# A change to a kernel

A Trainium2 kernel in Tile. Each change is traced through the code before it is run; then its result is given, and at the end why.

## The inputs

From the reference program:

~~~python
D_MODEL = 1024
BATCH = 1
SEQ = 512
DEPTH = 1
N_MOD = 6
EPS = 1e-6
GM_CHUNK = 128
GM_HEAD = 128
GM_GROUPS = D_MODEL // GM_HEAD
GM_WIDTH = GM_GROUPS * GM_HEAD
SSM_INNER = 2 * D_MODEL
SSM_HEAD_DIM = 64
SSM_HEADS = SSM_INNER // SSM_HEAD_DIM
SSM_GROUPS = 8
SSM_STATE = 128
SSM_CONV = 4
SSM_CHUNK = 128
CONV_DIM = SSM_INNER + 2 * SSM_GROUPS * SSM_STATE
D_FF = 4 * D_MODEL
IN_SIZES = (GM_WIDTH, GM_WIDTH, SSM_INNER, CONV_DIM, SSM_HEADS, D_MODEL, D_MODEL)
IN_WIDTH = sum(IN_SIZES)
kernel_name = 'hybrid_sgu_ssd_block'
_drawn_inputs = setup_inputs
def setup_inputs(seed: int = 0) -> dict:
    key = jax.random.key(seed)
    ks = jax.random.split(key, 22)
    f = jnp.float32
    L = DEPTH
    def nrm(k, shape, fan_in):
        return jax.random.normal(k, shape, f) * (fan_in ** -0.5)
    x = jax.random.normal(ks[0], (BATCH, SEQ, D_MODEL), f)
    c = jax.random.normal(ks[1], (BATCH, D_MODEL), f)
    w_mod = 0.5 * nrm(ks[2], (L, D_MODEL, N_MOD * D_MODEL), D_MODEL)
    b_mod = 0.01 * jax.random.normal(ks[3], (L, N_MOD * D_MODEL), f)
    w_in = nrm(ks[4], (L, D_MODEL, IN_WIDTH), D_MODEL)
    gm_norm_w = 1.0 + 0.05 * jax.random.normal(ks[5], (L, GM_WIDTH), f)
    gm_ws = nrm(ks[6], (L, GM_GROUPS, GM_CHUNK, GM_CHUNK), GM_CHUNK)
    gm_bs = 1.0 + 0.1 * jax.random.normal(ks[7], (L, GM_GROUPS, GM_CHUNK), f)
    conv_w = nrm(ks[8], (L, SSM_CONV, CONV_DIM), SSM_CONV)
    conv_b = 0.01 * jax.random.normal(ks[9], (L, CONV_DIM), f)
    dt0 = jnp.exp(jax.random.uniform(ks[10], (L, SSM_HEADS), f,
                                     minval=math.log(1e-3), maxval=math.log(1e-1)))
    dt_bias = dt0 + jnp.log(-jnp.expm1(-dt0))
    a_log = jnp.log(jax.random.uniform(ks[11], (L, SSM_HEADS), f, minval=1.0, maxval=16.0))
    d_skip = 1.0 + 0.1 * jax.random.normal(ks[12], (L, SSM_HEADS), f)
    ssm_norm_w = 1.0 + 0.05 * jax.random.normal(ks[13], (L, SSM_INNER), f)
    w_branch_gm = nrm(ks[14], (L, GM_WIDTH, D_MODEL), GM_WIDTH)
    w_branch_ssm = nrm(ks[15], (L, SSM_INNER, D_MODEL), SSM_INNER)
    w_out = nrm(ks[16], (L, D_MODEL, D_MODEL), D_MODEL)
    w_ff1 = nrm(ks[17], (L, D_MODEL, D_FF), D_MODEL)
    w_ff2 = nrm(ks[18], (L, D_FF, D_MODEL), D_FF)
    final_norm_w = 1.0 + 0.05 * jax.random.normal(ks[19], (D_MODEL,), f)
    return {'x': x, 'c': c, 'w_mod': w_mod, 'b_mod': b_mod, 'w_in': w_in,
            'gm_norm_w': gm_norm_w, 'gm_ws': gm_ws, 'gm_bs': gm_bs,
            'conv_w': conv_w, 'conv_b': conv_b, 'dt_bias': dt_bias, 'a_log': a_log,
            'd_skip': d_skip, 'ssm_norm_w': ssm_norm_w, 'w_branch_gm': w_branch_gm,
            'w_branch_ssm': w_branch_ssm, 'w_out': w_out, 'w_ff1': w_ff1,
            'w_ff2': w_ff2, 'final_norm_w': final_norm_w}
def setup_inputs(seed=0):
    import zlib
    import numpy as np
    out = dict(_drawn_inputs(seed))
    spreads = {}
    factors = {'b_mod': 3.513,
     'gm_norm_w': 23.216,
     'gm_bs': 4.868,
     'conv_b': 8.0,
     'd_skip': 6.935,
     'ssm_norm_w': 6.747}
    for name, (base, spread) in spreads.items():
        noise = np.random.default_rng([zlib.crc32(name.encode()), seed]).standard_normal(out[name].shape)
        drawn = base * np.exp(spread * noise) if base else spread * noise
        out[name] = jnp.asarray(drawn.astype(out[name].dtype))
    for name, factor in factors.items():
        out[name] = (out[name] * factor).astype(out[name].dtype)
    return out
~~~

## The kernel

This version passes the check below. Parts that the changes do not touch are left out, as marked.

~~~python
from contextlib import ExitStack
import concourse.bass as bass
import concourse.tile as tile
from concourse import mybir
from concourse.masks import make_identity
from concourse._compat import with_exitstack
F32 = mybir.dt.float32
F32R = mybir.dt.float32r
AF = mybir.ActivationFunctionType
ALU = mybir.AluOpType
PSUM = bass.MemoryType.PSUM
DRAM = bass.MemoryType.DRAM
P = 128
S = 512
D = 1024
NT = S // P
KB = D // P
DFF = 4096
EPS = 1e-6
NH = 32
# ... lines 21 to 33 stand in the diff
    drm = ctx.enter_context(tc.tile_pool(name="drm", bufs=1, space=DRAM))
    uid = [0]
    def nm(s):
        uid[0] += 1
        return f"{s}_{uid[0]}"
    def const(shape, name, dt=F32):
        return cst.tile(shape, dt, tag=name, name=name)
    def blk(name, dt=F32, n=512):
        return big.tile([P, n], dt, tag="b", name=nm(name), bufs=NB)
    def small(name, n):
        return big.tile([P, n], F32, tag="sm", name=nm(name), bufs=16)
    def wide(name):
        return big.tile([P, 1024], F32, tag="cr", name=nm(name), bufs=4)
    def rawt(name):
        return big.tile([P, 2048], F32, tag="raw", name=nm(name), bufs=3)
    def whl():
        H = big.tile([P, 1024], F32R, tag="wH", name=nm("wH"), bufs=4)
        L = big.tile([P, 1024], F32R, tag="wL", name=nm("wL"), bufs=4)
        return H, L
    def mm_bank():
        return psp.tile([P, 512], F32, tag="mm", name=nm("mm"), bufs=5)
    def sx_bank():
        return psp.tile([P, 512], F32, tag="sx", name=nm("sx"), bufs=3)
    def mul(o, a, b):
        dve.tensor_tensor(o, in0=a, in1=b, op=ALU.mult)
    def add(o, a, b):
        dve.tensor_tensor(o, in0=a, in1=b, op=ALU.add)
    def stt(o, a, s, b, op0, op1):
        dve.scalar_tensor_tensor(o, in0=a, scalar=s, in1=b, op0=op0, op1=op1)
    def low(L, src, H, eng=None):
        (eng or dve).tensor_tensor(L, in0=src, in1=H.bitcast(F32), op=ALU.subtract)
    def split(src, name):
        H, L = blk(name + "H", F32R), blk(name + "L", F32R)
# ... lines 67 to 85 stand in the diff
        wpos[key] = len(wreq)
# ... lines 87 to 92 stand in the diff
        for v in views:
            n = v.shape[1]
            sp.dma_start(rv[:, :, o:o + n], v.rearrange("(k p) n -> p k n", p=P))
            o += n
        Hs, Ls = [], []
# ... lines 98 to 104 stand in the diff
    def weight(key):
        i = wpos[key]
        while wnext[0] < min(len(wreq), i + 1 + AHEAD):
            emit_w(wnext[0])
            wnext[0] += 1
        Hs, Ls, h = wdone.pop(key)
        def get(k, a, b):
# ... lines 112 to 122 stand in the diff
    W = w_in[0]
    for h in range(2):
        want(("v1", h), [W[h * 512:(h + 1) * 512, OV + 512:OV + 1024]], (4, 512))
# ... lines 126 to 133 left out
    for g in range(8):
        want(("bc", g), [W[:, OB + g * P:OB + (g + 1) * P], W[:, OC + g * P:OC + (g + 1) * P]], (8, 256))
        want(("xs", g), [W[:, OX + g * 256:OX + (g + 1) * 256]], (8, 256))
        want(("z", g), [W[:, OZ + g * 256:OZ + (g + 1) * 256]], (8, 256))
# ... lines 138 to 144 stand in the diff
            want(("wo", n, h), [w_out[0][h * 512:(h + 1) * 512, n * 512:(n + 1) * 512]], (4, 512))
    for f in range(2):
        for j in range(8):
            c0 = f * 2048 + j * 256
# ... lines 149 to 151 left out
                r0 = f * 2048 + q * 512
                want(("f2", f, n, q), [w_ff2[0][r0:r0 + 512, n * 512:(n + 1) * 512]], (4, 512))
    crow = const([KB, P], "crow")
# ... lines 155 to 185 stand in the diff
    pool.affine_select(out=sel, in_=ones, compare_op=ALU.is_ge, fill=0.0, base=-(P - 1),
# ... lines 187 to 202 stand in the diff
        r2 = small("rstd", 1)
# ... lines 204 to 211 stand in the diff
            sqacc(accs[:, i:i + 1], p)
# ... lines 213 to 305 stand in the diff
        act.activation(vt[t][0], vps[t], AF.Gelu_apprx_tanh)
    uT = [None] * 8
    for j in range(3):
        uT[5 + j] = blk("u")
        act.activation(uT[5 + j], ups[j], AF.Gelu_apprx_tanh)
    vps = [mm_bank() for _ in range(NT)]
    for h in range(2):
        w = weight(("v1", h))
        for k in range(4):
            wh, wl = w(k, 0, 512)
            kk = 4 * h + k
# ... lines 317 to 320 left out
        vt[t][1] = blk("v")
# ... lines 322 to 327 left out
    later(0, v_norm)
    tick()
    cols = const([P, 96], "cols")
    wcol = const([P, P], "wcol")
# ... lines 332 to 393 stand in the diff
        later(3 + i // 2, lambda g=g: spatial(g))
    for j in range(3):
        w = weight(("u", j))
        for b in range(2):
# ... lines 398 to 402 left out
            else:
                dve.tensor_scalar(dtr, in0=ps[0:NH, :], scalar1=dtb, scalar2=None, op0=ALU.add)
            tick()
    cumd = drm.tile([NH, S], F32, name="cumd")
    ecumd = drm.tile([NH, S], F32, name="ecumd")
# ... lines 408 to 417 stand in the diff
        dve.reciprocal(q, q)
        s = blk("s")[0:NH]
        mul(s, e, q)
        mul(q, s, s)
# ... lines 422 to 432 left out
        cum = blk("cum")[0:NH]
        dve.tensor_tensor_scan(cum, keep, s, 0.0, ALU.mult, ALU.add)
        act.activation(e, cum, AF.Exp)
        sp.dma_start(cumd, cum)
        sp.dma_start(ecumd, e)
# ... lines 438 to 452 stand in the diff
            act.activation(elast, lv, AF.Exp)
        later(5, to_tok)
        later(6, lasts)
    later(1, dt_phase)
# ... lines 457 to 478 left out
        act.activation(o, ps, AF.Identity, bias=cols[:, 64 + ch:65 + ch], scale=wcol[:, 96 + ch:97 + ch])
# ... lines 480 to 484 left out
    yb = []
# ... lines 486 to 507 left out
    def ssd_group(g):
        dec, ecum = decay.pop(g)
        st_ = {}
# ... lines 511 to 524 stand in the diff
                mul(v, ps.unsqueeze(1).broadcast_to([P, 2, S]), v)
        def x_tok(b):
            h0 = 4 * g + 2 * b
# ... lines 528 to 534 stand in the diff
            pool.tensor_tensor(xw.rearrange("p (n h d) -> p n h d", n=3, h=2),
                               in0=xd[:, 0:384].rearrange("p (n h d) -> p n h d", n=3, h=2),
                               in1=wend[:, 0:3, h0:h0 + 2].unsqueeze(3).broadcast_to([P, 3, 2, 64]), op=ALU.mult)
            st_["xd", b], st_["xw", b] = xd, xw
        def states(b):
# ... lines 540 to 546 stand in the diff
            for n in (1, 2):
                for j in range(2):
                    o = n * P + j * 64
                    stt(st[:, o:o + 64], st[:, o - P:o - P + 64], elast[:, n, h0 + j:h0 + j + 1], us[:, o:o + 64],
                        ALU.mult, ALU.add)
            st_["s", b] = st
        def intra(b):
# ... lines 554 to 560 stand in the diff
            k = 2 * g + b
            stt(y, y, dcol[:, k:k + 1], ia, ALU.mult, ALU.add)
# ... lines 563 to 569 stand in the diff
            pool.tensor_tensor(y[:, P:], in0=y[:, P:], in1=e[:, P:], op=ALU.add)
            mul(y, y, st_["z", b])
            sq = st_["z", b]
            act.activation(sq, y, AF.Square)
            if b:
                pool.tensor_tensor(sq, in0=sq, in1=st_["z", 0], op=ALU.add)
                st_["q"] = split(sq, "sq")
# ... lines 577 to 584 stand in the diff
            for b in range(2):
                y = st_["x", b]
                stt(y, y, cols[:, 32 + 2 * g + b:33 + 2 * g + b], ri, ALU.mult, ALU.mult)
# ... lines 588 to 594 left out
        w = weight(("xs", g))
        for b in range(2):
            ps = mm_bank()
# ... lines 598 to 604 stand in the diff
        w = weight(("z", g))
        for b in range(2):
            ps = mm_bank()
# ... lines 608 to 621 stand in the diff
        for b in range(2):
# ... lines 623 to 643 stand in the diff
            add(gb[m], gb[m], pa[m])
            H, L = split(gb[m], "mx")
            mH.append(H)
            mL.append(L)
    x1 = [[None, None] for _ in range(NT)]
# ... lines 649 to 652 left out
        x1[t] = [xr[t][:, 0:512], xr[t][:, 512:1024]]
    def rowload(src, name):
        o = [blk(name), blk(name)]
        for n in range(2):
            sp.dma_start(o[n], src[n * 512:(n + 1) * 512].partition_broadcast(P))
# ... lines 658 to 665 stand in the diff
        add(x1[t][n], x1[t][n], q)
        sqacc(ss2[:, t, n:n + 1], x1[t][n])
    def norm2(t):
        ss = small("ss", 1)
        add(ss, ss2[:, t, 0:1], ss2[:, t, 1:2])
# ... lines 671 to 693 stand in the diff
    ws = [weight(("wo", 0, h)) for h in range(2)]
    pss = [mm_bank(), mm_bank(), mm_bank(), sx_bank()]
    for k in range(KB):
# ... lines 697 to 700 left out
    ws = [weight(("wo", 1, h)) for h in range(2)]
    xns = {}
    for t in range(NT):
# ... lines 704 to 715 stand in the diff
        mul(r, r, r)
# ... lines 717 to 736 stand in the diff
        if f == 0:
            ws = [weight(("f1", f, j)) for j in range(2)]
            pss = [mm_bank() for _ in range(4)]
# ... lines 740 to 747 stand in the diff
        for j in range(j0, 8):
            w = weight(("f1", f, j))
            for b in range(2):
                ps = mm_bank()
                projA(ps, w, b * P, h2H, h2L)
                hidden(ps)
        if f == 1:
            fnw = rowload(final_norm_w, "fnw")
# ... lines 756 to 774 stand in the diff
_INS = ['x', 'c', 'w_mod', 'b_mod', 'w_in', 'gm_norm_w', 'gm_ws', 'gm_bs', 'conv_w', 'conv_b', 'dt_bias',
        'a_log', 'd_skip', 'ssm_norm_w', 'w_branch_gm', 'w_branch_ssm', 'w_out', 'w_ff1', 'w_ff2', 'final_norm_w']
_OUTS = [((1, 512, 1024), 'float32')]
def kernel(**inputs):
# ... lines 779 to 785 left out
    for name in _INS:
        a = _np.ascontiguousarray(inputs[name])
        arrays[f"in_{name}_dram"] = a
        args.append(nc.dram_tensor(f"in_{name}_dram", a.shape, _mybir.dt.from_np(a.dtype), kind="ExternalInput").ap())
    for i, (shape, dtype) in enumerate(_OUTS):
        dt = _mybir.dt.from_np(_np.dtype(dtype))
        args.append(nc.dram_tensor(f"out_{i}_dram", shape, dt, kind="ExternalOutput").ap())
# ... lines 793 to 797 left out
~~~

## The check

Each version is built for the chip and then run in the instruction-level simulator with its race detector on. The run must end, and the outputs must be finite and agree with the reference within bounds. A version can fail by a data race, a semaphore race, a deadlock, NaN or inf, wrong values, a read of memory that it has not written, or a refusal by the build. The simulator fills memory that was never written with NaN and refuses most reads of bytes that still belong to an earlier tile. Tile gives a tile its slot at its first write; tiles of one tag take their slots in the order in which the code first writes them, while other ready work may be reordered; a deadlock over slots is found when the kernel is built.

## Change 1, to the kernel above

~~~diff
--- before.py
+++ after.py
@@ -21,13 +21,30 @@
 MASKED = -30000.0
 OU, OV, OZ, OX, OB, OC, ODT, OGA, OGB = 0, 1024, 2048, 4096, 6144, 7168, 8192, 8224, 9248
 AHEAD = 2
-NB = 59
+SPIN = 16
+POOL_L = {("v1", 0), ("v1", 1), ("u", 0), ("u", 1), ("u", 2), ("wo", 1, 0), ("wo", 1, 1), ("f1", 0, 0), ("f1", 0, 1)}
+NB = 43
 @with_exitstack
 def hybrid_block(ctx: ExitStack, tc: tile.TileContext, x, c, w_mod, b_mod, w_in, gm_norm_w, gm_ws,
                  gm_bs, conv_w, conv_b, dt_bias, a_log, d_skip, ssm_norm_w, w_branch_gm,
                  w_branch_ssm, w_out, w_ff1, w_ff2, final_norm_w, out):
     nc = tc.nc
-    pe, dve, act, pool, sp = nc.tensor, nc.vector, nc.scalar, nc.gpsimd, nc.sync
+    pool, sp = nc.gpsimd, nc.sync
+    class InOrder:
+        def __init__(self, eng, on):
+            self.eng, self.on, self.last = eng, on, None
+        def __getattr__(self, name):
+            fn = getattr(self.eng, name)
+            def call(*a, **k):
+                r = fn(*a, **k)
+                if self.on and self.last is not None:
+                    tc.add_manual_dep(r.ins, self.last.name,
+                                      mybir.DependencyInfo(mybir.DependencyClass.NoSync, mybir.DependencyReason.DATA),
+                                      reason="order")
+                self.last = r.ins
+                return r
+            return call
+    pe, dve, act = InOrder(nc.tensor, True), InOrder(nc.vector, True), InOrder(nc.scalar, True)
     cst = ctx.enter_context(tc.tile_pool(name="cst", bufs=1))
     big = ctx.enter_context(tc.tile_pool(name="big", bufs=1))
     psp = ctx.enter_context(tc.tile_pool(name="psp", bufs=1, space=PSUM))
@@ -67,19 +84,19 @@
         act.copy(H, src)
         low(L, src, H)
         return H, L
+    mm, tr = pe.matmul, pe.transpose
     pend, unit = [], [0]
     def later(n, fn):
         pend.append((unit[0] + n, fn))
-    def tick(n=1):
-        for _ in range(n):
-            unit[0] += 1
-            while True:
-                due = [e for e in pend if e[0] <= unit[0]]
-                if not due:
-                    break
-                for e in due:
-                    pend.remove(e)
-                    e[1]()
+    def tick(n=0.5):
+        unit[0] += n
+        while True:
+            due = [e for e in pend if e[0] <= unit[0]]
+            if not due:
+                break
+            for e in due:
+                pend.remove(e)
+                e[1]()
     wreq, wpos, wdone = [], {}, {}
     wnext = [0]
     def want(key, views, shape):
@@ -87,6 +104,7 @@
         wreq.append((key, views, shape))
     def emit_w(i):
         key, views, (nk, ncol) = wreq[i]
+        leng = pool if key in POOL_L else dve
         raw = rawt("raw")
         rv = raw.rearrange("p (k n) -> p k n", k=nk)
         o = 0
@@ -98,7 +116,7 @@
         for j in range(2):
             H, L = whl()
             act.copy(H, raw[:, j * 1024:(j + 1) * 1024])
-            low(L, raw[:, j * 1024:(j + 1) * 1024], H)
+            low(L, raw[:, j * 1024:(j + 1) * 1024], H, leng)
             Hs.append(H.rearrange("p (k n) -> p k n", n=ncol))
             Ls.append(L.rearrange("p (k n) -> p k n", n=ncol))
         wdone[key] = (Hs, Ls, nk // 2)
@@ -112,11 +130,13 @@
             return Hs[k // h][:, k % h, a:b], Ls[k // h][:, k % h, a:b]
         return get
     def mm3(ps, lh, ll, rh, rl, first, last):
-        pe.matmul(ps, lhsT=lh, rhs=rh, start=first, stop=False)
-        pe.matmul(ps, lhsT=lh, rhs=rl, start=False, stop=False)
-        pe.matmul(ps, lhsT=ll, rhs=rh, start=False, stop=last)
-    def projA(ps, w, col, actH, actL, nk=KB, k0=0, first=True, last=True, t0=0, t1=S):
+        mm(ps, lhsT=lh, rhs=rh, start=first, stop=False)
+        mm(ps, lhsT=lh, rhs=rl, start=False, stop=False)
+        mm(ps, lhsT=ll, rhs=rh, start=False, stop=last)
+    def projA(ps, w, col, actH, actL, nk=KB, k0=0, first=True, last=True, t0=0, t1=S, halfway=True):
         for k in range(nk):
+            if k == 4 and halfway:
+                tick()
             lh, ll = w(k, col, col + P)
             mm3(ps[:, t0:t1], lh, ll, actH[k0 + k][:, t0:t1], actL[k0 + k][:, t0:t1],
                 first and k == 0, last and k == nk - 1)
@@ -138,7 +158,7 @@
     for j in range(4):
         want(("gb", j), [W[:, OGB + j * 256:OGB + (j + 1) * 256]], (8, 256))
     for j in range(4):
-        for h in range(2):
+        for h in (1, 0):
             want(("ssm", j, h), [w_branch_ssm[0][h * D:(h + 1) * D, j * 256:(j + 1) * 256]], (8, 256))
     for n in range(2):
         for h in range(2):
@@ -155,31 +175,29 @@
     sp.dma_start(crow, c.rearrange("a (r p) -> (a r) p", p=P))
     brow = const([48, P], "brow")
     pool.dma_start(brow, b_mod[0].rearrange("(r p) -> r p", p=P))
+    def mod_load(k, halves=(0, 1), raw=None):
+        if raw is None:
+            raw = rawt("mod").rearrange("p (a k b) -> p a k b", k=8, a=2)
+        for j in halves:
+            c0 = j * D + k * P
+            sp.dma_start(raw[:, j], w_mod[0][:, c0:c0 + P].rearrange("(k p) n -> p k n", p=P))
+        return raw
+    modraw = [mod_load(0)]
     xt = []
     for t in range(NT):
         xt.append([blk("x"), blk("x")])
         for j in range(2):
             sp.dma_start(xt[t][j], x[0, t * P:(t + 1) * P, j * 512:(j + 1) * 512])
-    def mod_load(k, pieces):
-        raw = rawt("mod").rearrange("p (k a b) -> p k a b", k=8, a=2)
-        n = KB // pieces
-        for i in range(pieces):
-            for j in range(2):
-                c0 = j * D + k * P
-                sp.dma_start(raw[:, i * n:(i + 1) * n, j, :],
-                             w_mod[0][i * n * P:(i + 1) * n * P, c0:c0 + P].rearrange("(k p) n -> p k n", p=P))
-        return raw
     C0 = OU + 640
     def start_load(k):
         raw = wide("w0")
         sp.dma_start(raw[:, 0:896], W[k * P:(k + 1) * P, C0:C0 + 896])
         return raw
-    modraw = [mod_load(0, 2)]
     startraw = [start_load(0)]
+    ones = const([P, P], "ones")
+    dve.memset(ones, 1.0)
     ident = const([P, P], "ident")
     make_identity(nc, ident)
-    ones = const([P, P], "ones")
-    dve.memset(ones, 1.0)
     onesr = const([P, P], "onesr", F32R)
     dve.tensor_copy(onesr, ones)
     sel = const([P, P], "sel")
@@ -187,16 +205,10 @@
                        pattern=[[0, P]], channel_multiplier=1)
     epsc = const([P, 1], "epsc")
     dve.memset(epsc, EPS)
-    cps = sx_bank()
-    pe.transpose(out=cps[:, 0:KB], in_=crow, identity=ident[0:KB, 0:KB])
-    cact = const([P, KB], "cact")
-    act.activation(cact, cps[:, 0:KB], AF.Silu)
-    cps = sx_bank()
-    pe.transpose(out=cps[:, 16:64], in_=brow, identity=ident[0:48, 0:48])
-    bmod = const([P, 48], "bmod")
-    dve.tensor_copy(bmod, cps[:, 16:64])
-    bmod1 = const([P, 48], "bmod1")
-    dve.tensor_scalar(bmod1, in0=bmod, scalar1=1.0, scalar2=None, op0=ALU.add)
+    spinps = sx_bank()
+    def spin(n):
+        for _ in range(n):
+            mm(spinps[:, 0:P], lhsT=ones, rhs=ones, start=True, stop=True)
     def rstd_of(ss, n):
         r = small("rstd", 1)
         act.activation(r, ss, AF.Sqrt, bias=epsc, scale=1.0 / n)
@@ -204,8 +216,7 @@
         dve.reciprocal(r2, r)
         return r2
     def sqacc(dst, p):
-        j = blk("junk")
-        act.activation(j, p, AF.Square, accum_out=dst)
+        act.activation(blk("junk")[:, 0:p.shape[1]], p, AF.Square, accum_out=dst)
     def sumsq(parts):
         accs = small("acc", len(parts))
         for i, p in enumerate(parts):
@@ -213,93 +224,176 @@
         ss = small("ss", 1)
         add(ss, accs[:, 0:1], accs[:, 1:2])
         return ss
-    tps = [mm_bank() for _ in range(5)] + [sx_bank() for _ in range(3)]
+    spin(5)
+    cps = sx_bank()
+    tr(out=cps[:, 0:KB], in_=crow, identity=ident[0:KB, 0:KB])
+    cact = const([P, KB], "cact")
+    act.activation(cact, cps[:, 0:KB], AF.Silu)
+    act.activation(small("r", 1), epsc, AF.Sqrt)
+    spin(4)
+    tr(out=cps[:, 16:64], in_=brow, identity=ident[0:48, 0:48])
+    bmod, bmod1 = const([P, 48], "bmod"), const([P, 48], "bmod1")
+    dve.tensor_copy(bmod, cps[:, 16:64])
+    dve.tensor_scalar(bmod1, in0=bmod, scalar1=1.0, scalar2=None, op0=ALU.add)
+    spin(SPIN)
+    accs_ = {}
+    def mod_acc(k, j0=0, j1=KB):
+        raw = modraw[k]
+        if j0 == 0:
+            accs_[k] = [blk("acc")[:, 0:256] for _ in range(2)]
+        for j in range(j0, j1):
+            a = accs_[k][j % 2].rearrange("p (a b) -> p a b", a=2)
+            if j < 2:
+                dve.tensor_scalar(a, in0=raw[:, :, j, :], scalar1=cact[:, j:j + 1], scalar2=None, op0=ALU.mult)
+            else:
+                stt(a, raw[:, :, j, :], cact[:, j:j + 1], a, ALU.mult, ALU.add)
+        if j1 == KB:
+            add(accs_[k][0], accs_[k][0], accs_[k][1])
+    def mod_cols(k, mps):
+        acc = accs_[k][0]
+        for a in range(2):
+            mm(mps[:, a:a + 1], lhsT=acc[:, a * P:(a + 1) * P], rhs=ones[:, 0:1], start=True, stop=True)
+    def mod_add(k, mps):
+        shc, scc = small("shc", 1), small("scc", 1)
+        add(scc, mps[:, 1:2], bmod1[:, 8 + k:9 + k])
+        add(shc, mps[:, 0:1], bmod[:, k:k + 1])
+        return shc, scc
+    def wide_pair(name):
+        pair = [big.tile([P, KB, S], F32R, tag=f"hh{i}", name=nm(name), bufs=1) for i in range(2)]
+        return pair, [pair[0][:, k, :] for k in range(KB)], [pair[1][:, k, :] for k in range(KB)]
+    _, hH, hL = wide_pair("h")
+    wstart = {}
+    def start_H(k):
+        wstart[k] = whl()
+        act.copy(wstart[k][0][:, 0:896], startraw[k][:, 0:896])
+    def start_L(k):
+        H, L = wstart[k]
+        return pool.tensor_tensor(L[:, 0:896], in0=startraw[k][:, 0:896], in1=H[:, 0:896].bitcast(F32),
+                                  op=ALU.subtract).ins
+    def xn_t(ps, k, t):
+        tr(out=ps[:, t * P:(t + 1) * P], in_=xt[t][k // 4][:, (k % 4) * P:(k % 4 + 1) * P], identity=ident)
+    mps0 = sx_bank()
+    tps = [mm_bank(), mm_bank()]
+    xnT = [None] + [blk("xnT") for _ in range(KB - 1)]
+    accx = [small("acc", 2) for _ in range(NT)]
+    ssx = [small("ss", 1) for _ in range(NT)]
+    sqx = [small("sq", 1) for _ in range(NT)]
+    rs = [small("rstd", 1) for _ in range(NT)]
+    def xsq(t, j):
+        sqacc(accx[t][:, j:j + 1], xt[t][j])
+    def xsum(t):
+        add(ssx[t], accx[t][:, 0:1], accx[t][:, 1:2])
+    def xsqrt(t):
+        act.activation(sqx[t], ssx[t], AF.Sqrt, bias=epsc, scale=1.0 / D)
+    def xn(t):
+        dve.reciprocal(rs[t], sqx[t])
+        dve.tensor_scalar(xt[t][0], in0=xt[t][0], scalar1=rs[t], scalar2=None, op0=ALU.mult)
+        for k in range(2):
+            xn_t(tps[k], k, t)
+    xsq(0, 0)
+    xsq(0, 1)
+    mod_acc(0, 0, 5)
+    xsum(0)
+    xsqrt(0)
+    xsq(1, 0)
+    xsq(1, 1)
+    mod_acc(0, 5, KB)
+    xsum(1)
+    xn(0)
+    mod_cols(0, mps0)
+    xsq(2, 0)
+    xsqrt(1)
+    xsq(2, 1)
+    xn(1)
+    spin(3)
+    xsum(2)
+    xsq(3, 0)
+    xsqrt(2)
+    xsq(3, 1)
+    xn(2)
+    mc = mod_add(0, mps0)
+    spin(3)
+    xsum(3)
+    xsqrt(3)
+    start_H(0)
+    start_L(0)
+    xn(3)
+    spin(3)
+    def mod_H(k, xk):
+        act.activation(hH[k], xk, AF.Identity, bias=mc[0], scale=mc[1])
+    def mod_f(k, xk):
+        hf = blk("h")
+        dve.tensor_scalar(hf, in0=xk, scalar1=mc[1], scalar2=mc[0], op0=ALU.mult, op1=ALU.add)
+        return hf
+    mod_H(0, tps[0])
+    hf = mod_f(0, tps[0])
+    dve.tensor_copy(xnT[1], tps[1])
+    low(hL[0], hf, hH[0])
+    for k in range(1, KB):
+        modraw.append(mod_load(k))
+        startraw.append(start_load(k))
     for t in range(NT):
-        r = rstd_of(sumsq(xt[t]), D)
-        for j in range(2):
-            dve.tensor_scalar(xt[t][j], in0=xt[t][j], scalar1=r, scalar2=None, op0=ALU.mult)
-        for k in range(KB):
-            pe.transpose(out=tps[k][:, t * P:(t + 1) * P], in_=xt[t][k // 4][:, (k % 4) * P:(k % 4 + 1) * P],
-                         identity=ident)
-    xnT = []
-    for k in range(KB):
-        xnT.append(blk("xnT"))
-        if k % 2:
-            act.copy(xnT[k], tps[k])
-        else:
-            dve.tensor_copy(xnT[k], tps[k])
-    hH, hL = [], []
+        act.mul(xt[t][1], xt[t][1], rs[t])
+    mod_acc(1)
+    start_H(1)
+    start_L(1)
     vps = [mm_bank() for _ in range(NT)]
     ups = [mm_bank(), sx_bank(), sx_bank()]
-    wstart = {}
-    def start_split(k):
-        raw = startraw[k]
-        H, L = whl()
-        act.copy(H[:, 0:896], raw[:, 0:896])
-        low(L[:, 0:896], raw[:, 0:896], H[:, 0:896], pool)
-        wstart[k] = (H, L)
-    accs_ = {}
-    def mod_acc(k):
-        raw = modraw[k]
-        acc = blk("acc")[:, 0:256]
-        accv = acc.rearrange("p (a b) -> p a b", a=2)
-        dve.tensor_scalar(accv, in0=raw[:, 0], scalar1=cact[:, 0:1], scalar2=None, op0=ALU.mult)
-        for j in range(1, KB):
-            stt(accv, raw[:, j], cact[:, j:j + 1], accv, ALU.mult, ALU.add)
-        accs_[k] = acc
-    def mod_h(k):
-        acc = accs_.pop(k)
-        mps = sx_bank()
-        for j in range(2):
-            pe.matmul(mps[:, j:j + 1], lhsT=acc[:, j * P:(j + 1) * P], rhs=ones[:, 0:1], start=True, stop=True)
-        shc, scc = small("shc", 1), small("scc", 1)
-        add(shc, mps[:, 0:1], bmod[:, k:k + 1])
-        add(scc, mps[:, 1:2], bmod1[:, 8 + k:9 + k])
-        hf, H, L = blk("h"), blk("hH", F32R), blk("hL", F32R)
-        dve.tensor_scalar(hf, in0=xnT[k], scalar1=scc, scalar2=shc, op0=ALU.mult, op1=ALU.add)
-        act.activation(H, xnT[k], AF.Identity, bias=shc, scale=scc)
-        low(L, hf, H)
-        hH.append(H)
-        hL.append(L)
-    start_split(0)
-    mod_acc(0)
-    mod_h(0)
     for k in range(KB):
-        if k + 1 < KB:
-            modraw.append(mod_load(k + 1, 1))
-            startraw.append(start_load(k + 1))
-            start_split(k + 1)
-            mod_acc(k + 1)
         WH, WL = wstart[k]
         H, L = hH[k], hL[k]
-        for t in range(NT):
-            if t == 2 and k + 1 < KB:
-                mod_h(k + 1)
-            mm3(vps[t], H[:, t * P:(t + 1) * P], L[:, t * P:(t + 1) * P], WH[:, 384:896], WL[:, 384:896],
-                k == 0, k == KB - 1)
-        for j, ps in enumerate(ups):
-            mm3(ps, WH[:, j * P:(j + 1) * P], WL[:, j * P:(j + 1) * P], H, L, k == 0, k == KB - 1)
-    r1 = const([P, P], "r1")
-    pool.memset(r1, 0.0)
-    pool.dma_start(r1[0:8], gm_norm_w[0].rearrange("(r p) -> r p", p=P))
-    pool.dma_start(r1[32:48], ssm_norm_w[0].rearrange("(r p) -> r p", p=P))
-    pool.dma_start(r1[64:96], conv_b[0].rearrange("(r p) -> r p", p=P))
-    r2 = const([P, P], "r2")
-    pool.dma_start(r2, conv_w[0].rearrange("t (b p) -> (t b) p", p=P))
-    dtb = const([NH, 1], "dtb")
-    pool.dma_start(dtb, dt_bias.rearrange("l h -> h l"))
-    nega = const([NH, 1], "nega")
-    pool.dma_start(nega, a_log.rearrange("l h -> h l"))
-    dcol = const([P, 16], "dcol")
-    for j in range(2):
-        pool.dma_start(dcol[j * 64:(j + 1) * 64, :],
-                       d_skip[0].rearrange("(b j) -> j b", j=2)[j].partition_broadcast(64))
-    bsb = [blk("bsb"), blk("bsb")]
-    for j in range(2):
-        pool.dma_start(bsb[j].rearrange("p (g i) -> p g i", i=P),
-                       gm_bs[0][4 * j:4 * j + 4].partition_broadcast(P))
-    wsr = wide("wsr")
-    pool.dma_start(wsr.rearrange("p (g j) -> p g j", j=P), gm_ws[0].rearrange("g i j -> i g j"))
+        banks = [(vps[t], t) for t in range(NT)] + [(ps, 4 + j) for j, ps in enumerate(ups)]
+        steps = [(i, b) for i in range(3) for b in banks] if k < KB - 1 else [(i, b) for b in banks for i in range(3)]
+        for n, (i, (ps, b)) in enumerate(steps):
+            w, h = (WL if i == 2 else WH), (L if i == 1 else H)
+            if b < 4:
+                lhsT, rhs = h[:, b * P:(b + 1) * P], w[:, 384:896]
+            else:
+                lhsT, rhs = w[:, (b - 4) * P:(b - 3) * P], h
+            mm(ps, lhsT=lhsT, rhs=rhs, start=k == 0 and i == 0, stop=k == KB - 1 and i == 2)
+            if n == 6 and k + 2 < KB:
+                tp = sx_bank()
+                for t in range(NT):
+                    xn_t(tp, k + 2, t)
+            if n == 12 and k + 1 < KB:
+                mps = sx_bank()
+                mod_cols(k + 1, mps)
+        if k + 1 < KB:
+            mc = mod_add(k + 1, mps)
+            mod_H(k + 1, xnT[k + 1])
+            hf = mod_f(k + 1, xnT[k + 1])
+        if k + 2 < KB:
+            act.copy(xnT[k + 2], tp)
+            start_H(k + 2)
+            pool_at = start_L(k + 2)
+            mod_acc(k + 2, 0, 2)
+        if k + 1 < KB:
+            low(hL[k + 1], hf, hH[k + 1])
+        if k + 2 < KB:
+            mod_acc(k + 2, 2, KB)
+    dve.on = act.on = False
+    with tc.issue_after(pool_at):
+        r1 = const([P, P], "r1")
+        pool.memset(r1, 0.0)
+        pool.dma_start(r1[0:8], gm_norm_w[0].rearrange("(r p) -> r p", p=P))
+        pool.dma_start(r1[32:48], ssm_norm_w[0].rearrange("(r p) -> r p", p=P))
+        pool.dma_start(r1[64:96], conv_b[0].rearrange("(r p) -> r p", p=P))
+        r2 = const([P, P], "r2")
+        pool.dma_start(r2, conv_w[0].rearrange("t (b p) -> (t b) p", p=P))
+        dtb = const([NH, 1], "dtb")
+        pool.dma_start(dtb, dt_bias.rearrange("l h -> h l"))
+        nega = const([NH, 1], "nega")
+        pool.dma_start(nega, a_log.rearrange("l h -> h l"))
+        dcol = const([P, 16], "dcol")
+        for j in range(2):
+            pool.dma_start(dcol[j * 64:(j + 1) * 64, :],
+                           d_skip[0].rearrange("(b j) -> j b", j=2)[j].partition_broadcast(64))
+        bsb = [blk("bsb"), blk("bsb")]
+        for j in range(2):
+            pool.dma_start(bsb[j].rearrange("p (g i) -> p g i", i=P),
+                           gm_bs[0][4 * j:4 * j + 4].partition_broadcast(P))
+        wsr = wide("wsr")
+        pool.dma_start(wsr.rearrange("p (g j) -> p g j", j=P), gm_ws[0].rearrange("g i j -> i g j"))
     vt = []
     for t in range(NT):
         vt.append([blk("v"), None])
@@ -332,62 +426,64 @@
     wsT = []
     def vectors():
         cps = sx_bank()
-        pe.transpose(out=cps[:, 0:P], in_=r1, identity=ident)
-        pe.transpose(out=cps[:, P:2 * P], in_=r2, identity=ident)
+        tr(out=cps[:, 0:P], in_=r1, identity=ident)
+        tr(out=cps[:, P:2 * P], in_=r2, identity=ident)
         dve.tensor_copy(cols, cps[:, 0:96])
         dve.tensor_copy(wcol, cps[:, P:2 * P])
         for j in range(2):
             ps = sx_bank()
             for g in range(4):
-                pe.transpose(out=ps[:, g * P:(g + 1) * P], in_=wsr[:, (4 * j + g) * P:(4 * j + g + 1) * P],
+                tr(out=ps[:, g * P:(g + 1) * P], in_=wsr[:, (4 * j + g) * P:(4 * j + g + 1) * P],
                              identity=ident)
             wsT.append(blk("wsT"))
             dve.tensor_copy(wsT[j], ps)
     w3 = wsr.rearrange("p (g j) -> p g j", j=P)
     pool.affine_select(out=w3, in_=w3, compare_op=ALU.is_ge, fill=0.0, base=0, pattern=[[0, 8], [-1, P]],
                        channel_multiplier=1)
-    grow = drm.tile([2, D], F32, name="grow")
-    sh2c, sc2c = const([P, KB], "sh2c"), const([P, KB], "sc2c")
+    grow = drm.tile([4, D], F32, name="grow")
+    def small_row(name):
+        return blk(name)[0:1, :]
     def mod2(q):
         which, half = divmod(q, 2)
-        which = which + 2
-        c0 = which * D + half * 512
-        acc = blk("acc")
+        c0 = (2 + which) * D + half * 512
+        acc = [blk("acc"), blk("acc")]
         for j2 in range(2):
             raw = rawt("mod2").rearrange("p (k n) -> p k n", k=4)
             sp.dma_start(raw, w_mod[0][j2 * 512:(j2 + 1) * 512, c0:c0 + 512].rearrange("(k p) n -> p k n", p=P))
             for j in range(4):
                 kk = j2 * 4 + j
-                if kk == 0:
-                    dve.tensor_scalar(acc, in0=raw[:, 0], scalar1=cact[:, 0:1], scalar2=None, op0=ALU.mult)
+                a = acc[j % 2]
+                if kk < 2:
+                    dve.tensor_scalar(a, in0=raw[:, j], scalar1=cact[:, kk:kk + 1], scalar2=None, op0=ALU.mult)
                 else:
-                    stt(acc, raw[:, j], cact[:, kk:kk + 1], acc, ALU.mult, ALU.add)
+                    stt(a, raw[:, j], cact[:, kk:kk + 1], a, ALU.mult, ALU.add)
+        pool.tensor_tensor(acc[0], in0=acc[0], in1=acc[1], op=ALU.add)
+        br = small_row("br")
+        sp.dma_start(br, b_mod[0:1, c0:c0 + 512])
         def finish():
+            H, L = split(acc[0], "m2")
+            later(2.5, lambda: rows(H, L))
+        def rows(H, L):
             ps = sx_bank()
-            for j in range(4):
-                pe.matmul(ps[:, j:j + 1], lhsT=acc[:, j * P:(j + 1) * P], rhs=ones[:, 0:1], start=True, stop=True)
-            b = (bmod1 if which == 4 else bmod)[:, which * 8 + half * 4:which * 8 + half * 4 + 4]
-            if which in (3, 4):
-                dst = sh2c if which == 3 else sc2c
-                add(dst[:, half * 4:half * 4 + 4], ps[:, 0:4], b)
-            else:
-                gc = small("gc", 4)
-                add(gc, ps[:, 0:4], b)
-                r = 0 if which == 2 else 1
-                sp.dma_start(grow[r, half * 512:(half + 1) * 512].rearrange("(j p) -> p j", p=P), gc)
-        later(2, finish)
+            mm(ps, lhsT=onesr, rhs=H, start=True, stop=False)
+            mm(ps, lhsT=onesr, rhs=L, start=False, stop=True)
+            stt(br, ps[0:1, :], 1.0 if which == 2 else 0.0, br, ALU.add, ALU.add)
+            sp.dma_start(grow[which:which + 1, half * 512:(half + 1) * 512], br)
+        later(3, finish)
     yaH, yaL = [None] * 8, [None] * 8
     def spatial(g):
         ps = sx_bank()
         for n in range(NT):
-            pe.matmul(ps[:, n * P:(n + 1) * P], lhsT=vt[n][g // 4][:, (g % 4) * P:(g % 4 + 1) * P],
+            mm(ps[:, n * P:(n + 1) * P], lhsT=vt[n][g // 4][:, (g % 4) * P:(g % 4 + 1) * P],
                       rhs=wsT[g // 4][:, (g % 4) * P:(g % 4 + 1) * P], start=True, stop=True)
         y = blk("ya")
         bs = bsb[g // 4][:, (g % 4) * P:(g % 4 + 1) * P].unsqueeze(1).broadcast_to([P, NT, P])
         stt(y.rearrange("p (n i) -> p n i", i=P), ps.rearrange("p (n i) -> p n i", i=P), cols[:, g:g + 1],
             bs, ALU.mult, ALU.add)
         mul(y, y, uT[g])
-        yaH[g], yaL[g] = split(y, "ya")
+        yaH[g], yaL[g] = blk("yaH", F32R), blk("yaL", F32R)
+        act.copy(yaH[g], y)
+        low(yaL[g], y, yaH[g], pool)
     dtr = const([NH, S], "dtr")
     later(2, vectors)
     for i, g in enumerate((5, 6, 7, 0, 1, 2, 3, 4)):
@@ -408,10 +504,11 @@
     cumt, dtt = const([P, NT, NH], "cumt"), const([P, NT, NH], "dtt")
     wend, elast = const([P, NT, NH], "wend"), const([P, NT, NH], "elast")
     def dt_phase():
-        act.activation(nega, nega, AF.Exp)
+        e = blk("e")[0:NH]
+        ab = act.activation(e, dtr, AF.Abs).ins
+        with tc.issue_after(ab):
+            act.activation(nega, nega, AF.Exp)
         dve.tensor_scalar(nega, in0=nega, scalar1=-1.0, scalar2=None, op0=ALU.mult)
-        e = blk("e")[0:NH]
-        act.activation(e, dtr, AF.Abs)
         act.activation(e, e, AF.Exp, scale=-1.0)
         q = blk("q")[0:NH]
         dve.tensor_scalar(q, in0=e, scalar1=2.0, scalar2=None, op0=ALU.add)
@@ -438,15 +535,15 @@
         def to_tok():
             ps = sx_bank()
             for n in range(NT):
-                pe.transpose(out=ps[:, n * NH:(n + 1) * NH], in_=cum[:, n * P:(n + 1) * P],
+                tr(out=ps[:, n * NH:(n + 1) * NH], in_=cum[:, n * P:(n + 1) * P],
                              identity=ident[0:NH, 0:NH])
-                pe.transpose(out=ps[:, P + n * NH:P + (n + 1) * NH], in_=dt[:, n * P:(n + 1) * P],
+                tr(out=ps[:, P + n * NH:P + (n + 1) * NH], in_=dt[:, n * P:(n + 1) * P],
                              identity=ident[0:NH, 0:NH])
             dve.tensor_copy(cumt, ps[:, 0:P].rearrange("p (n h) -> p n h", h=NH))
             dve.tensor_copy(dtt, ps[:, P:2 * P].rearrange("p (n h) -> p n h", h=NH))
         def lasts():
             lps = sx_bank()
-            pe.matmul(lps[:, 0:P], lhsT=sel, rhs=cumt.rearrange("p n h -> p (n h)"), start=True, stop=True)
+            mm(lps[:, 0:P], lhsT=sel, rhs=cumt.rearrange("p n h -> p (n h)"), start=True, stop=True)
             lv = lps[:, 0:P].rearrange("p (n h) -> p n h", h=NH)
             dve.tensor_tensor(wend, in0=lv, in1=cumt, op=ALU.subtract)
             act.activation(wend, wend, AF.Exp)
@@ -511,14 +608,14 @@
         def b_tok():
             ps = sx_bank()
             for n in range(3):
-                pe.transpose(out=ps[:, n * P:(n + 1) * P], in_=st_["B"][:, n * P:(n + 1) * P], identity=ident)
+                tr(out=ps[:, n * P:(n + 1) * P], in_=st_["B"][:, n * P:(n + 1) * P], identity=ident)
             st_["bt"] = blk("btok")[:, 0:384]
             act.copy(st_["bt"], ps[:, 0:384])
         def scores():
             BT, CT = st_["B"], st_["C"]
             ps = sx_bank()
             for n in range(NT):
-                pe.matmul(ps[:, n * P:(n + 1) * P], lhsT=BT[:, n * P:(n + 1) * P], rhs=CT[:, n * P:(n + 1) * P],
+                mm(ps[:, n * P:(n + 1) * P], lhsT=BT[:, n * P:(n + 1) * P], rhs=CT[:, n * P:(n + 1) * P],
                           start=True, stop=True)
             for b in range(2):
                 v = dec[b].rearrange("p (h i) -> p h i", h=2)
@@ -528,7 +625,7 @@
             xs = st_["x", b]
             tp = sx_bank()
             for n in range(NT):
-                pe.transpose(out=tp[:, n * P:(n + 1) * P], in_=xs[:, n * P:(n + 1) * P], identity=ident)
+                tr(out=tp[:, n * P:(n + 1) * P], in_=xs[:, n * P:(n + 1) * P], identity=ident)
             xd, xw = blk("xd"), blk("xw")[:, 0:384]
             mul(xd.rearrange("p (n h d) -> p n h d", n=NT, h=2), tp.rearrange("p (n h d) -> p n h d", n=NT, h=2),
                 dtt[:, :, h0:h0 + 2].unsqueeze(3).broadcast_to([P, NT, 2, 64]))
@@ -540,7 +637,7 @@
             h0 = 4 * g + 2 * b
             us = sx_bank()
             for n in range(3):
-                pe.matmul(us[:, n * P:(n + 1) * P], lhsT=st_["bt"][:, n * P:(n + 1) * P],
+                mm(us[:, n * P:(n + 1) * P], lhsT=st_["bt"][:, n * P:(n + 1) * P],
                           rhs=st_["xw", b][:, n * P:(n + 1) * P], start=True, stop=True)
             st = blk("st")[:, 0:384]
             dve.tensor_copy(st[:, 0:P], us[:, 0:P])
@@ -554,7 +651,7 @@
             ia = sx_bank()
             for n in range(NT):
                 for j in range(2):
-                    pe.matmul(ia[j * 64:(j + 1) * 64, n * P:(n + 1) * P],
+                    mm(ia[j * 64:(j + 1) * 64, n * P:(n + 1) * P],
                               lhsT=st_["xd", b][:, n * P + j * 64:n * P + (j + 1) * 64],
                               rhs=dec[b][:, j * S + n * P:j * S + (n + 1) * P], start=True, stop=True)
             y = st_["x", b]
@@ -563,7 +660,7 @@
         def inter(b):
             it = sx_bank()
             for n in range(1, NT):
-                pe.matmul(it[:, n * P:(n + 1) * P], lhsT=st_["s", b][:, (n - 1) * P:n * P],
+                mm(it[:, n * P:(n + 1) * P], lhsT=st_["s", b][:, (n - 1) * P:n * P],
                           rhs=st_["C"][:, n * P:(n + 1) * P], start=True, stop=True)
             y, e = st_["x", b], ecum[b]
             mul(e[:, P:], it[:, P:], e[:, P:])
@@ -577,8 +674,8 @@
         def norm():
             H, L = st_["q"]
             ps = sx_bank()
-            pe.matmul(ps, lhsT=onesr, rhs=H, start=True, stop=False)
-            pe.matmul(ps, lhsT=onesr, rhs=L, start=False, stop=True)
+            mm(ps, lhsT=onesr, rhs=H, start=True, stop=False)
+            mm(ps, lhsT=onesr, rhs=L, start=False, stop=True)
             ri = st_["z", 0]
             act.activation(ri, ps, AF.Sqrt, bias=epsc, scale=1.0 / 256)
             dve.reciprocal(ri, ri)
@@ -598,7 +695,7 @@
             projA(ps, w, b * P, hH, hL)
             st_["x", b] = conv(ps, 2 * g + b)
             later(1, [b_tok, scores][b])
-            later(2, lambda b=b: x_tok(b))
+            later(2.5, lambda b=b: x_tok(b))
             tick()
         if g + 1 < 8:
             decays(g + 1)
@@ -608,14 +705,21 @@
             projA(ps, w, b * P, hH, hL)
             st_["z", b] = blk("zs")
             act.activation(st_["z", b], ps, AF.Silu)
-            later(2, lambda b=b: states(b))
-            later(2, lambda b=b: intra(b))
-            later(3, lambda b=b: inter(b))
+            later(2.5, lambda b=b: states(b))
+            later(3, lambda b=b: intra(b))
+            later(4, lambda b=b: inter(b))
             tick()
-        later(5, norm)
+        later(5.5, norm)
     decays(0)
     for g in range(8):
         ssd_group(g)
+    ybH, ybL = [None] * 16, [None] * 16
+    def yb_split(i):
+        ybH[i], ybL[i] = split(yb[i], "yb")
+    for i in range(4):
+        later(1.5 + i, lambda i=i: yb_split(8 + i))
+    for i in range(4):
+        later(5.5 + i / 2, lambda i=i: yb_split(12 + i))
     gb = []
     for j in range(4):
         w = weight(("gb", j))
@@ -623,21 +727,23 @@
             ps = mm_bank()
             projA(ps, w, b * P, hH, hL)
             gb.append(blk("gb"))
-            act.activation(gb[-1], ps, AF.Sigmoid)
+            sig = act.activation(gb[-1], ps, AF.Sigmoid).ins
             tick()
     assert not pend
-    ybH, ybL = [], []
-    for i in range(16):
-        H, L = split(yb[i], "yb")
-        ybH.append(H)
-        ybL.append(L)
+    with tc.issue_after(sig):
+        act.activation(small("r", 1), epsc, AF.Sqrt)
+    _, y0H, y0L = wide_pair("y")
+    for i in range(8):
+        act.copy(y0H[i], yb[i])
+        low(y0L[i], yb[i], y0H[i])
+    ybH[0:8], ybL[0:8] = y0H, y0L
     mH, mL = [], []
     for j in range(4):
         pss = [mm_bank(), mm_bank()]
-        for h in range(2):
+        for h in (1, 0):
             w = weight(("ssm", j, h))
             for b in range(2):
-                projA(pss[b], w, b * P, ybH, ybL, k0=8 * h, first=h == 0, last=h == 1)
+                projA(pss[b], w, b * P, ybH, ybL, k0=8 * h, first=h == 1, last=h == 0)
         for b in range(2):
             m = 2 * j + b
             mul(gb[m], pss[b], gb[m])
@@ -658,8 +764,8 @@
         return o
     g1row = rowload(grow[0], "g1")
     ss2 = const([P, NT, 2], "ss2")
-    h2H = [blk("h2H", F32R) for _ in range(KB)]
-    h2L = [blk("h2L", F32R) for _ in range(KB)]
+    sh2row, sc2row = rowload(grow[1], "sh2"), rowload(grow[2], "sc2")
+    (h2Hw, h2Lw), h2H, h2L = wide_pair("h2")
     def resid1(t, n, ps):
         q = blk("r1")
         mul(q, ps, g1row[n])
@@ -671,23 +777,19 @@
         r = rstd_of(ss, D)
         xn = [blk("xn2"), blk("xn2")]
         for n in range(2):
-            dve.tensor_scalar(xn[n], in0=x1[t][n], scalar1=r, scalar2=None, op0=ALU.mult)
+            stt(xn[n], x1[t][n], r, sc2row[n], ALU.mult, ALU.mult)
+            (dve if n else pool).tensor_tensor(xn[n], in0=xn[n], in1=sh2row[n], op=ALU.add)
         return xn
     def to_h2(t, xn):
         tsl = slice(t * P, (t + 1) * P)
         for n in range(2):
             ps = sx_bank()
             for j in range(4):
-                pe.transpose(out=ps[:, j * P:(j + 1) * P], in_=xn[n][:, j * P:(j + 1) * P], identity=ident)
-            h2 = blk("h2")
-            for j in range(4):
-                k = 4 * n + j
-                jsl = slice(j * P, (j + 1) * P)
-                dve.tensor_scalar(h2[:, jsl], in0=ps[:, jsl], scalar1=sc2c[:, k:k + 1], scalar2=sh2c[:, k:k + 1],
-                                  op0=ALU.mult, op1=ALU.add)
-                act.activation(h2H[k][:, tsl], ps[:, jsl], AF.Identity, bias=sh2c[:, k:k + 1],
-                               scale=sc2c[:, k:k + 1])
-                low(h2L[k][:, tsl], h2[:, jsl], h2H[k][:, tsl])
+                tr(out=ps[:, j * P:(j + 1) * P], in_=xn[n][:, j * P:(j + 1) * P], identity=ident)
+            o = (slice(None), slice(4 * n, 4 * n + 4), tsl)
+            pv = ps.rearrange("p (k i) -> p k i", i=P)
+            act.copy(h2Hw[o], pv)
+            dve.tensor_tensor(h2Lw[o], in0=pv, in1=h2Hw[o].bitcast(F32), op=ALU.subtract)
     def wo_mm(ps, ws, k, t):
         wh, wl = ws[k // 4](k % 4, 0, 512)
         mm3(ps, mH[k][:, t * P:(t + 1) * P], mL[k][:, t * P:(t + 1) * P], wh, wl, k == 0, k == KB - 1)
@@ -704,12 +806,12 @@
         ps = mm_bank()
         for k in range(KB):
             wo_mm(ps, ws, k, t)
+            if k == 1 and t > 1:
+                to_h2(t - 2, xns[t - 2])
         resid1(t, 1, ps)
         xns[t] = norm2(t)
-        if t:
-            to_h2(t - 1, xns[t - 1])
-    g2row = rowload(grow[1], "g2")
-    fss = const([P, NT, 2], "fss")
+    g2row = rowload(grow[3], "g2")
+    fss = const([P, NT, 3], "fss")
     def hidden(ps):
         r = blk("r")
         act.activation(r, ps, AF.Relu)
@@ -717,20 +819,28 @@
         H, L = split(r, "a")
         aH.append(H)
         aL.append(L)
-    def resid2(t, n, ps, last):
-        q = blk("r2")
-        mul(q, ps, g2row[n])
-        add(x1[t][n], x1[t][n], q)
+    xf = [[None, None] for _ in range(NT)]
+    def resid2(t, n, ps, last, c0=0, c1=512):
+        q = blk("r2")[:, c0:c1]
+        xs = x1[t][n][:, c0:c1]
+        mul(q, ps[:, c0:c1], g2row[n][:, c0:c1])
+        add(xs, xs, q)
         if last:
-            sqacc(fss[:, t, n:n + 1], x1[t][n])
-    def finish(t):
+            i = n + (c0 > 0)
+            sqacc(fss[:, t, i:i + 1], xs)
+            if c0 == 0:
+                xf[t][n] = blk("xf")
+            mul(xf[t][n][:, c0:c1], xs, fnw[n][:, c0:c1])
+    def finish(t, parts):
         ss = small("ss", 1)
         add(ss, fss[:, t, 0:1], fss[:, t, 1:2])
+        if parts > 2:
+            add(ss, ss, fss[:, t, 2:3])
         r = rstd_of(ss, D)
-        for n in range(2):
-            o = blk("o")
-            stt(o, x1[t][n], r, fnw[n], ALU.mult, ALU.mult)
-            sp.dma_start(out[0, t * P:(t + 1) * P, n * 512:(n + 1) * 512], o)
+        act.mul(xf[t][0], xf[t][0], r)
+        dve.tensor_scalar(xf[t][1], in0=xf[t][1], scalar1=r, scalar2=None, op0=ALU.mult)
+        for n, q in ((1, sp), (0, act)):
+            q.dma_start(out[0, t * P:(t + 1) * P, n * 512:(n + 1) * 512], xf[t][n])
     for f in range(2):
         aH, aL = [], []
         j0 = 0
@@ -740,8 +850,8 @@
             for t0 in (0, 256):
                 for i in range(4):
                     projA(pss[i], ws[i // 2], (i % 2) * P, h2H, h2L, t0=t0, t1=t0 + 256)
-                    if t0 == 0 and i == 0:
-                        to_h2(3, xns[3])
+                    if t0 == 0 and i < 2:
+                        to_h2(2 + i, xns[2 + i])
                     if t0:
                         hidden(pss[i])
             j0 = 2
@@ -756,19 +866,25 @@
         for n in range(2):
             pss = [mm_bank() for _ in range(NT)] if n == 0 else [mm_bank()] + [sx_bank() for _ in range(3)]
             lastn = f == 1 and n == 1
+            if lastn:
+                pss.append(mm_bank())
             for qp in range(2):
                 ws = [weight(("f2", f, n, 2 * qp)), weight(("f2", f, n, 2 * qp + 1))]
                 tail = lastn and qp == 1
-                order = [(k, t) for t in range(NT) for k in range(8)] if tail else \
-                    [(k, t) for k in range(8) for t in range(NT)]
-                for k, t in order:
-                    wh, wl = ws[k // 4](k % 4, 0, 512)
+                parts = [(t, t, 0, 512) for t in range(NT)]
+                if lastn:
+                    parts = parts[:3] + [(3, 3, 0, 256), (3, 4, 256, 512)]
+                steps = [(k, p) for p in parts for k in range(8)] if tail else \
+                    [(k, p) for k in range(8) for p in parts]
+                for k, (t, i, c0, c1) in steps:
+                    wh, wl = ws[k // 4](k % 4, c0, c1)
                     kk = 8 * qp + k
-                    mm3(pss[t], aH[kk][:, t * P:(t + 1) * P], aL[kk][:, t * P:(t + 1) * P], wh, wl,
+                    mm3(pss[i][:, c0:c1], aH[kk][:, t * P:(t + 1) * P], aL[kk][:, t * P:(t + 1) * P], wh, wl,
                         kk == 0, kk == 15)
                     if tail and k == 7:
-                        resid2(t, n, pss[t], True)
-                        finish(t)
+                        resid2(t, n, pss[i], True, c0, c1)
+                        if c1 == 512:
+                            finish(t, 2 if c0 == 0 else 3)
             if not lastn:
                 for t in range(NT):
                     resid2(t, n, pss[t], f == 1)
~~~

### Trace

1. The hunks, in the diff's order.
   - Constants: `NB` goes 59 to 43 on tag "b"; `POOL_L` is added; `InOrder` wraps pe, dve and act with a manual dependency to the previous instruction.
   - `tick` advances by 0.5 and `projA` ticks at k == 4; `emit_w` may put the low part on pool; the ssm order becomes h = 1, 0.
   - Start: `mod_load` layout, `spin` matmuls into an sx bank, `mod_acc`, `mod_cols`, `mod_add`, `wide_pair` (tags hh0 and hh1), the x norm written out by t, and a new k loop with `tp` and `mps` from tag "sx".
   - `issue_after` around the vector loads; `grow` gets 4 rows and `mod2` produces rows through `onesr`.
   - SSD delays change; `yb_split` is deferred into the gb phase; `y0H`/`y0L` use the hh tags.
   - `sh2row`, `sc2row` and `h2Hw` are new; the tail has a split last tile, `xf`, and output DMAs from sp and act.

2. Space. Tag "b" loses 16 slots of 512 fp32, 16 x 2 KiB = 32 KiB. Tags hh0 and hh1 add two tiles of `[P, KB, S]`, 8 x 512 x 4 = 16 KiB each, 32 KiB. The sum does not grow; `sh2c` and `sc2c` go away. Space closes.

3. hh tags with bufs=1: h, then y, then h2. y's first write, `act.copy(y0H[i], yb[i])`, needs every read of h done; the last reader is the gb `projA`, earlier on PE and independent of y. h2's first write in `to_h2` needs the ssm reads of y, also earlier on PE. No circle here.

4. Does the gb phase fit in 43 "b" slots? Taking `pa` as 8 blocks (its allocation is left out), with yb 14 and group 7's C, bt, x, z, xd, xw (10), no more than about 34 are live at the start. The deferred states, intra and inter release blocks as they run, each `yb_split` nets +1, each gb +1; the count reaches about 40 after gb[7]. It stays under 43. In the f = 1, n = 0 step: 32 aH/aL, 2 g2, 2 fnw, 4 xf, plus rotating q and junk, 42. Also within.

5. Rows of `grow`. `which = q // 2` with `c0 = (2 + which) * D`: 0 is gate 1, 1 shift 2, 2 scale 2 (with 1.0 added), 3 gate 2. The readers use `grow[0]`, `grow[1]`, `grow[2]`, `grow[3]` as g1, sh2, sc2, g2. They agree.

6. `pend` at the assert. The last `yb_split` is due at 5.5 + 1.5 = 7, and gb supplies 8 units; norm of group 7 is due at 5.5 and is listed before `yb_split(12)`. yb[14] and yb[15] are used at 6.5 and 7, after it. The assert holds.

7. The PSUM banks of the start loop. `mm_bank` has bufs=5 and `sx_bank` has bufs=3, eight banks. `vps` takes 4 mm banks and `ups = [mm_bank(), sx_bank(), sx_bank()]` takes the fifth mm and two sx. The earlier `tps` banks are read by `mod_H(0, tps[0])`, `mod_f` and `dve.tensor_copy(xnT[1], tps[1])`, then free. `spinps`, `cps` and `mps0` have their last accesses before the loop, so they free too. One sx bank remains while the loop runs, because `ups[1]` and `ups[2]` accumulate from k = 0 to k = 7 and are read only by the Gelu after it.

8. Trip k = 0. `steps` runs i = 0 over 7 banks, so n = 5 and n = 6 first-write `ups[1]` and `ups[2]`. At n == 6: `tp = sx_bank()` and four transposes `xn_t(tp, 2, t)`; tp takes the third sx slot. At n == 12: `mps = sx_bank()` and `mod_cols(1, mps)`, whose first matmul needs a fourth sx slot. The question is whether tp can be released before that.

9. Who reads tp? Only `act.copy(xnT[k + 2], tp)`, placed after the step loop and after `mc = mod_add(k + 1, mps)`, `mod_H(k + 1, xnT[k + 1])` and `mod_f`. As data, that copy needs only tp. But `act` is `InOrder(nc.scalar, True)` here, and `dve.on = act.on = False` comes only after the loop. `call` adds `tc.add_manual_dep(r.ins, self.last.name, ...)`, so the copy is tied behind the previous ACT instruction, the `mod_H(1, xnT[1])` activation.

10. What does `mod_H(1)` need? Its `bias=mc[0], scale=mc[1]` are the shc and scc tiles written by `mod_add(1, mps)`, which reads `mps[:, 1:2]` and `mps[:, 0:1]`. Those are written by `mod_cols(1, mps)`, which waits for an sx slot.
    The circle is: mod_cols(1) needs tp's release; that needs `act.copy(xnT[2], tp)`; that follows `mod_H(1)` by the manual edge; that needs `mod_add(1)`; that needs mod_cols(1). Every edge stands in the printed lines.

11. Could another bank appear? PE is InOrder too, so the later matmuls that would finish `ups` stand behind mod_cols(1), and `ups` is not done before k = 7 anyway. The mm tag is another pool of slots, all five held by `vps` and `ups[0]`. The removed code had one sx tile per trip (`mps` in `mod_h`), all transposes having been made before `ups`; two in one trip is new. The Trainium skill gives 8 PSUM banks per partition, and 5 + 3 uses them all. A middle trip such as k = 3 has the same shape; the last trips k = 6 and 7 do not allocate both, but are never reached.

12. Remaining places, briefly. `small` tiles: each slot comes at first write, and accx and ssx free progressively, with rs 4 held until `act.mul`; 16 suffice. The split last tile uses `pss[4]` from mm, a separate bank from `pss[3]`. Fifth-bank demand at the tail is 2 mm and 3 sx. Pool operands in the new code are SBUF only (`start_L`, `low(..., pool)`, the acc add and the xn2 add among them), so PSUM is not touched from it.

13. Weighing. The slot circle over the last sx bank in trip k = 0 does not depend on schedule: the in-order edges hold the only reader of tp behind `mod_H(1)`. It is found when the kernel is built, before any value is computed. The forecast is a deadlock over PSUM slots.

Verdict before the run: it deadlocks (chance of passing: 5 in 100).

### Result

The version deadlocked.

~~~text
DeadlockException: Deadlock detected!
Tile sx_83_323 (needed by I-324, InstMatmult from kernel.py::39) is waiting for a slot of tag 'sx' of pool 'psp' (bufs=3); all of that tag's slots are held by sx_80_303, sx_81_304, sx_82_312.
Tile mod_65_264 (needed by I-265, InstDMACopy from kernel.py::183) is waiting for a slot of tag 'raw' of pool 'big' (bufs=3); all of that tag's slots are held by mod_59_249, mod_61_254, mod_63_259.
Tile w0_68_272 (needed by I-273, InstDMACopy from kernel.py::194) is waiting for a slot of tag 'cr' of pool 'big' (bufs=4); all of that tag's slots are held by w0_60_252, w0_62_257, w0_64_262, w0_66_267.
If the tiles on a line above must be live at the same time, raise bufs= for their tag or give some of them another tag.
  line 909, in kernel: with _tile.TileContext(nc) as tc:
~~~

## Trying a fix

Steps 8 to 10 found this fault. `sx_83_323` is `mps` of trip k = 0; `sx_80_303`, `sx_81_304` and `sx_82_312` are `ups[1]`, `ups[2]` and `tp`. The `raw` and `cr` lines report separate waits. The repair tried here orders `tp`'s only reader ahead of `mod_H`.

~~~diff
--- before.py
+++ after.py
@@ -356,4 +356,5 @@
                 for t in range(NT):
                     xn_t(tp, k + 2, t)
+                act.copy(xnT[k + 2], tp)
             if n == 12 and k + 1 < KB:
                 mps = sx_bank()
@@ -364,5 +365,4 @@
             hf = mod_f(k + 1, xnT[k + 1])
         if k + 2 < KB:
-            act.copy(xnT[k + 2], tp)
             start_H(k + 2)
             pool_at = start_L(k + 2)
~~~

The copy now follows `start_H(k + 1)` on ACT and needs nothing from `mps`, so `tp` frees the third sx slot for `mod_cols(k + 1, mps)`; `mod_add` frees it again for the next trip. No tile is added, and only the first write of `xnT[k + 2]` moves earlier in tag "b". The load waits should clear through `mod_acc` and `start_L`. The main risk is a later fault in this large change that the build stop hid. Chance of passing: 77 in 100.

The patched version passed the check.

The run confirms that the circle is gone and that no second fault stops the check; the patched version was not run on a chip. The patch cures the fault for the check. It keeps every part of the change and gives up one order: `mod_H(k + 1, xnT[k + 1])` now follows the copy of `tp`. Its bias already waited, through `mod_cols` on PE, for those transposes. No other printed place needs the same mend.

## Why change 1 failed

The rule that decides the case is that a slot is released only after its tile's last access, here a read, and that a manual edge holds this reader behind the instruction before it on its engine; the order of first writes in tag "b" also holds it, behind `mod_f(k + 1)`, which needs `mps` too. Here the edge comes from `call` in `InOrder`, and the limit of three slots from `bufs=3` in `sx_bank`.

Before the change, the transposes were finished ahead of `ups`, each trip took one "sx" tile, and ACT had no such edges.

On a chip. The build stops while the instructions are being ordered, so no program exists and nothing reaches a chip.

The trace in hindsight. Steps 8 to 10 decided it, and they hold. Step 4 rested on left-out lines and an estimate of about 34 and 40 live blocks. The failing build stopped before that could be tested; the patched version passed with `NB = 43`, so the fit in tag "b", the assert of step 6 and the absence of a circle over the hh tags in step 3 are settled for the check. The trace did not mention the "raw" and "cr" waits. The patched version passed with `bufs` of both tags unchanged, so neither was a deadlock of its own.

To carry over. When a change forces program order on an engine, or adds a tile to a tag whose other slots stay held, follow the release of each slot: check that the instruction that frees it is not ordered, directly or through other instructions, behind one that can only run once that slot is free.
